# Per-half choice of seven-product pairs in the down projection, with resized activation, weight-sum and residual tiles

A Trainium2 kernel in Tile, reviewed for correctness before it was run.

## The reference

~~~python
import jax, jax.numpy as jnp
from jax import lax
import numpy as np
D_MODEL = 2048
BATCH = 1
SEQ = 256
DEPTH = 1
D_RNN = 2048
N_RNN_BLOCKS = 8
RNN_BLOCK = D_RNN // N_RNN_BLOCKS
CONV_WIDTH = 4
LRU_C = 8.0
N_Q_HEADS = 32
N_KV_HEADS = 4
HEAD_DIM = 64
Q_GROUP = N_Q_HEADS // N_KV_HEADS
WINDOW = 128
ATTN_BLOCK = 128
ROPE_THETA = 10000.0
D_FF = 4 * D_MODEL
RMS_EPS = 1e-6
NEG_INF = -1e30
IN_SPLITS = (D_RNN, D_RNN, N_Q_HEADS * HEAD_DIM, N_KV_HEADS * HEAD_DIM, N_KV_HEADS * HEAD_DIM, D_MODEL, D_MODEL)
IN_OFFSETS = tuple(int(o) for o in np.cumsum(IN_SPLITS)[:-1])
D_IN = int(sum(IN_SPLITS))
kernel_name = "hybrid_rglru_swa_sink_gated_block"
def rmsnorm(x, g):
    xf = x.astype(jnp.float32)
    y = xf * lax.rsqrt(jnp.mean(xf * xf, axis=-1, keepdims=True) + RMS_EPS)
    return (y * g.astype(jnp.float32)).astype(x.dtype)
def rope(x, positions):
    half = HEAD_DIM // 2
    inv_freq = ROPE_THETA ** (-jnp.arange(0, HEAD_DIM, 2, dtype=jnp.float32) / HEAD_DIM)
    ang = positions.astype(jnp.float32)[..., None] * inv_freq
    cos = jnp.cos(ang)[:, :, None, :]
    sin = jnp.sin(ang)[:, :, None, :]
    xf = x.astype(jnp.float32)
    x1, x2 = xf[..., :half], xf[..., half:]
    out = jnp.concatenate([x1 * cos - x2 * sin, x2 * cos + x1 * sin], axis=-1)
    return out.astype(x.dtype)
def causal_depthwise_conv(x, w, b):
    S = x.shape[1]
    xp = jnp.pad(x, ((0, 0), (CONV_WIDTH - 1, 0), (0, 0)))
    y = b
    for k in range(CONV_WIDTH):
        y = y + xp[:, k:k + S] * w[k]
    return y
def rg_lru(x, positions, w_a, b_a, w_x, b_x, lam):
    B, S, _ = x.shape
    xf = x.astype(jnp.float32)
    xb = xf.reshape(B, S, N_RNN_BLOCKS, RNN_BLOCK)
    r = jax.nn.sigmoid(jnp.einsum('bsni,nij->bsnj', xb, w_a.astype(jnp.float32)).reshape(B, S, D_RNN) + b_a)
    i = jax.nn.sigmoid(jnp.einsum('bsni,nij->bsnj', xb, w_x.astype(jnp.float32)).reshape(B, S, D_RNN) + b_x)
    log_a = -LRU_C * r * jax.nn.softplus(-lam.astype(jnp.float32))
    a = jnp.exp(log_a)
    mult = jnp.sqrt(-jnp.expm1(2.0 * log_a))
    reset = (positions == 0)[..., None]
    a = jnp.where(reset, 0.0, a)
    mult = jnp.where(reset, 1.0, mult)
    b = mult * (i * xf)
    def combine(left, right):
        a_l, b_l = left
        a_r, b_r = right
        return a_l * a_r, a_r * b_l + b_r
    _, h = lax.associative_scan(combine, (a, b), axis=1)
    return h.astype(x.dtype)
def sliding_window_sink_attention(q, k, v, sinks):
    B, S = q.shape[0], q.shape[1]
    T = ATTN_BLOCK
    NB = S // T
    scale = HEAD_DIM ** -0.5
    qb = q.reshape(B, NB, T, N_KV_HEADS, Q_GROUP, HEAD_DIM) * scale
    kb = k.reshape(B, NB, T, N_KV_HEADS, HEAD_DIM)
    vb = v.reshape(B, NB, T, N_KV_HEADS, HEAD_DIM)
    pad = ((0, 0), (1, 0), (0, 0), (0, 0), (0, 0))
    kk = jnp.concatenate([jnp.pad(kb, pad)[:, :-1], kb], axis=2)
    vv = jnp.concatenate([jnp.pad(vb, pad)[:, :-1], vb], axis=2)
    scores = jnp.einsum('bnqhgd,bnkhd->bnhgqk', qb, kk).astype(jnp.float32)
    qi = jnp.arange(T)[:, None]
    ki = jnp.arange(2 * T)[None, :]
    dist = qi + T - ki
    band = (dist >= 0) & (dist < WINDOW)
    not_pad = (jnp.arange(NB)[:, None, None] > 0) | (ki >= T)[None]
    valid = (band[None] & not_pad)[None, :, None, None]
    scores = jnp.where(valid, scores, NEG_INF)
    sink = sinks.astype(jnp.float32).reshape(N_KV_HEADS, Q_GROUP)[None, None, :, :, None, None]
    m = jnp.maximum(jnp.max(scores, axis=-1, keepdims=True), sink)
    p = jnp.exp(scores - m)
    denom = jnp.sum(p, axis=-1, keepdims=True) + jnp.exp(sink - m)
    probs = (p / denom).astype(v.dtype)
    out = jnp.einsum('bnhgqk,bnkhd->bnqhgd', probs, vv)
    return out.reshape(B, S, N_Q_HEADS * HEAD_DIM)
def setup_inputs(seed: int = 0) -> dict:
    key = jax.random.key(seed)
    ks = jax.random.split(key, 20)
    f32 = jnp.float32
    L = DEPTH
    def nrm(k, shape, scale):
        return jax.random.normal(k, shape, f32) * scale
    def gain(k):
        return 1.0 + 0.05 * jax.random.normal(k, (L, D_MODEL), f32)
    x = jax.random.normal(ks[0], (BATCH, SEQ, D_MODEL), f32)
    positions = jnp.broadcast_to(jnp.arange(SEQ, dtype=jnp.int32)[None, :], (BATCH, SEQ))
    u = jax.random.uniform(ks[9], (L, D_RNN), f32, 0.9, 0.999)
    a0 = u ** (1.0 / LRU_C)
    lru_lambda = jnp.log(a0) - jnp.log1p(-a0)
    return {
        "x": x,
        "positions": positions,
        "norm_mix_pre": gain(ks[1]),
        "w_in": nrm(ks[2], (L, D_MODEL, D_IN), D_MODEL ** -0.5),
        "conv_w": nrm(ks[3], (L, CONV_WIDTH, D_RNN), CONV_WIDTH ** -0.5),
        "conv_b": nrm(ks[4], (L, D_RNN), 0.01),
        "w_rg_a": nrm(ks[5], (L, N_RNN_BLOCKS, RNN_BLOCK, RNN_BLOCK), RNN_BLOCK ** -0.5),
        "b_rg_a": nrm(ks[6], (L, D_RNN), 0.01),
        "w_rg_x": nrm(ks[7], (L, N_RNN_BLOCKS, RNN_BLOCK, RNN_BLOCK), RNN_BLOCK ** -0.5),
        "b_rg_x": nrm(ks[8], (L, D_RNN), 0.01),
        "lru_lambda": lru_lambda,
        "attn_sinks": nrm(ks[10], (L, N_Q_HEADS), 0.5),
        "w_rnn_proj": nrm(ks[11], (L, D_RNN, D_MODEL), D_RNN ** -0.5),
        "w_attn_proj": nrm(ks[12], (L, N_Q_HEADS * HEAD_DIM, D_MODEL), (N_Q_HEADS * HEAD_DIM) ** -0.5),
        "w_out": nrm(ks[13], (L, D_MODEL, D_MODEL), D_MODEL ** -0.5),
        "norm_mix_post": gain(ks[14]),
        "norm_mlp_pre": gain(ks[15]),
        "w_mlp_up": nrm(ks[16], (L, D_MODEL, D_FF), D_MODEL ** -0.5),
        "w_mlp_down": nrm(ks[17], (L, D_FF, D_MODEL), D_FF ** -0.5),
        "norm_mlp_post": gain(ks[18]),
    }
def reference(x, positions, norm_mix_pre, w_in, conv_w, conv_b, w_rg_a, b_rg_a, w_rg_x, b_rg_x, lru_lambda, attn_sinks, w_rnn_proj, w_attn_proj, w_out, norm_mix_post, norm_mlp_pre, w_mlp_up, w_mlp_down, norm_mlp_post):
    B, S, _ = x.shape
    for l in range(DEPTH):
        h = rmsnorm(x, norm_mix_pre[l])
        proj = h @ w_in[l]
        xr, yr, q, k, v, g_rnn, g_attn = jnp.split(proj, IN_OFFSETS, axis=-1)
        xr = causal_depthwise_conv(xr, conv_w[l], conv_b[l])
        xr = rg_lru(xr, positions, w_rg_a[l], b_rg_a[l], w_rg_x[l], b_rg_x[l], lru_lambda[l])
        y_rnn = xr * jax.nn.gelu(yr)
        q = rope(q.reshape(B, S, N_Q_HEADS, HEAD_DIM), positions)
        k = rope(k.reshape(B, S, N_KV_HEADS, HEAD_DIM), positions)
        v = v.reshape(B, S, N_KV_HEADS, HEAD_DIM)
        y_att = sliding_window_sink_attention(q, k, v, attn_sinks[l])
        mix = jax.nn.sigmoid(g_rnn) * (y_rnn @ w_rnn_proj[l]) + jax.nn.sigmoid(g_attn) * (y_att @ w_attn_proj[l])
        x = x + rmsnorm(mix @ w_out[l], norm_mix_post[l])
        h = rmsnorm(x, norm_mlp_pre[l])
        u = jnp.square(jax.nn.relu(h @ w_mlp_up[l]))
        x = x + rmsnorm(u @ w_mlp_down[l], norm_mlp_post[l])
    return x
_drawn_inputs = setup_inputs
def setup_inputs(seed=0):
    import zlib
    import numpy as np
    out = dict(_drawn_inputs(seed))
    spreads = {}
    factors = {'b_rg_a': 40.888, 'b_rg_x': 23.429, 'attn_sinks': 3.938}
    for name, (base, spread) in spreads.items():
        noise = np.random.default_rng([zlib.crc32(name.encode()), seed]).standard_normal(out[name].shape)
        drawn = base * np.exp(spread * noise) if base else spread * noise
        out[name] = __import__('jax').numpy.asarray(drawn.astype(out[name].dtype))
    for name, factor in factors.items():
        out[name] = (out[name] * factor).astype(out[name].dtype)
    return out
~~~

## The kernel before

This version passed the check below.

Parts that the change does not touch are left out, as marked.

~~~python
import numpy as np
import concourse.bass as bass
import concourse.tile as tile
from concourse import mybir
from concourse.masks import make_identity
F32 = mybir.dt.float32
F32R = mybir.dt.float32r
I32 = mybir.dt.int32
AF = mybir.ActivationFunctionType
ALU = mybir.AluOpType
AX = mybir.AxisListType
P = 128
D = 2048
S = 256
TB = 2
KT = 16
NH, NKV, HD = 32, 4, 64
DFF = 8192
EPS = 1e-6
NEG = -1e30
TWO_PI = 6.283185307179586476925286766559
WRAW, WHALF, T2, HELD = 4, 6, 8, 4
SEVEN = (0, 2, 4, 6, 8, 10, 12, 13)
PAIRS = 16
LENT = range(12, 32, 3)
def two_pi_parts():
    parts, lsb, rest = [], 2.0 ** -3, TWO_PI
    for _ in range(7):
        c = float(np.floor(rest / lsb) * lsb)
        parts.append(c)
        rest -= c
        lsb *= 2.0 ** -6
    return parts
class Ordered:
    def __init__(self, engine, pin):
# ... lines 36 to 39 left out
class Stream:
    def __init__(self, nc, pool, chunks, room, room_t, sums, wide):
        self.nc, self.pool, self.chunks, self.room, self.room_t = nc, pool, chunks, room, room_t
        self.sums, self.wide = sums, wide
        self.raw, self.parts = {}, {}
        self.loan, self.lend = (), None
# ... lines 46 to 50 left out
    def load_to(self, n):
        while self.loaded < min(n, 2 * len(self.chunks)):
            j = self.loaded
            c = slice(j % 2 * 1024, j % 2 * 1024 + 1024)
            if j in self.raw_rooms:
                t = self.raw_rooms.pop(j)
            elif j in self.loan:
                t = self.lend(f"wraw{j}")
            elif j < 2 * EXTRA or j // 2 in self.wide:
                if j % 2 == 0:
                    self.place = self.room(j)
                t = self.place[:, c]
            else:
                t = self.pool.tile([P, 1024], F32, tag="wraw", bufs=WRAW, name=f"wraw{j}")
            self.pin_load(self.nc.sync.dma_start(t, self.chunks[j // 2][:, c]))
            self.raw[j] = t
            self.loaded += 1
    def split_to(self, n):
        while self.split < min(n, 2 * len(self.chunks)):
            j = self.split
            if j // 2 in self.sums:
                self.split_sums(j)
                self.split += 2
# ... lines 74 to 83 left out
    def high(self, src, j):
        hi = self.high_rooms.pop(j, None)
        if hi is None:
            hi = self.pool.tile([P, 1024], F32R, tag="whi", bufs=WHALF, name=f"whi{j}")
        self.pin(self.nc.scalar.copy(hi, src))
        return hi
    def two_parts(self, src, j):
        hi = self.highs.pop(j) if j in self.highs else self.high(src, j)
        lo = self.pool.tile([P, 1024], F32R, tag="wlo", bufs=WHALF, name=f"wlo{j}")
        self.last_low = self.pin(self.nc.vector.tensor_tensor(lo, src, hi.bitcast(F32), ALU.subtract))
        return hi, lo
    def split_sums(self, j):
        self.load_to(j + 2)
        v = Ordered(self.nc.vector, lambda i: self.pin(i))
        a, b = self.raw.pop(j), self.raw.pop(j + 1)
        t, hi, lo = [self.room_t(part, j) for part in ("t", "thi", "tlo")]
        one, two, l, r = t[:, 0:1024], t[:, 1024:1536], slice(0, 512), slice(512, 1024)
        v.tensor_tensor(one.rearrange("p (a b) -> p a b", a=2), b[:, l].unsqueeze(1).to_broadcast([P, 2, 512]),
                        a.rearrange("p (a b) -> p a b", a=2), ALU.add)
        v.tensor_tensor(b[:, l], t[:, l], a[:, r], ALU.add)
        v.tensor_tensor(two, b[:, l], b[:, r], ALU.add)
        ahi, alo = self.two_parts(a, j)
        bhi, blo = self.two_parts(b, j + 1)
        self.pin(self.nc.scalar.copy(hi, t))
        v.tensor_tensor(lo, t, hi.bitcast(F32), ALU.subtract)
        parts = {"B11": (ahi[:, l], alo[:, l]), "B22": (ahi[:, r], alo[:, r]), "T2": (bhi[:, l], blo[:, l]),
                 "B21": (bhi[:, r], blo[:, r])}
        for i, name in enumerate(("T1", "T3", "T4")):
            c = slice(i * 512, i * 512 + 512)
            parts[name] = hi[:, c], lo[:, c]
        self.parts[j] = parts
    def ahead(self, j):
        self.split_to(j + AHEAD)
        more = sum(i in self.wide for i in range(j // 2 + 1, (j + WHALF + WRAW) // 2 + 1))
        self.load_to(max(2 * EXTRA, j + WHALF) + WRAW + (4 if more > 1 else 0))
    def half(self, run_ahead=True):
        j = self.at
        self.at += 1
        if run_ahead:
            self.ahead(j)
        else:
            self.split_to(j + 1)
        return self.parts.pop(j)
    def seven(self):
        j = self.at
        self.at += 2
        self.ahead(j)
        return self.parts.pop(j)
PRIO = 300
WARM = 7
WARM_ON = 4
AHEAD = 6
HELD_LAST = 5
R2_AT = 2
OPEN, OPEN_ROOMS = 6, 4
WARM_NORM = 6
EXTRA = 5
def layer(tc, x, g_cols, pos_t, pos_row, inv_freq, vecs, sinks, gains, w_kv, w_q, w_xy, w_rg, w_g, w_rp, w_ap, w_out,
          w_up, w_dn, out):
    nc = tc.nc
    from contextlib import ExitStack
    ctx = ExitStack()
    enter = ctx.enter_context
    const = enter(tc.tile_pool(name="const", bufs=1))
    wpool = enter(tc.tile_pool(name="w", bufs=2))
    big = enter(tc.tile_pool(name="big", bufs=4))
    ctx_b = ExitStack()
    more = ctx_b.enter_context(tc.tile_pool(name="more", bufs=8, side="right"))
    psa = enter(tc.tile_pool(name="psa", bufs=2, space=bass.MemoryType.PSUM))
# ... lines 153 to 155 left out
    def ordered(*args, **kw):
        return fix(mm(*args, **kw))
    chunks = [w_kv[i] for i in range(4)]
    for g in range(NKV):
        chunks += [w_g[16 + 4 * g + i] for i in range(4)]
        chunks += [w_q[4 * g + i] for i in range(4)]
    def xy_chunks(m):
        return [w_xy[4 * m + i] for i in range(4)] + [w_xy[16 + 4 * m + i] for i in range(4)]
    for m in range(4):
        chunks += xy_chunks(m)
        if m < 2:
            chunks += [w_ap[8 * m + i] for i in range(8)]
        if m < 3:
            chunks += [w_rg[m]]
    chunks += [w_g[i] for i in range(4)] + [w_rg[3]] + [w_g[4 + i] for i in range(4)]
    for j in range(4):
        if j < 2:
            chunks += [w_g[8 + 4 * j + i] for i in range(4)]
        chunks += [w_rp[4 * j + i] for i in range(4)]
    chunks += [w_out[i] for i in range(16)]
    sums, apart, downs = set(), set(), []
    for f in range(2):
        chunks += [w_up[32 * f + i] for i in range(32)]
        for n in range(2):
            downs.append(len(chunks))
            sums.update(len(chunks) + i for i in SEVEN)
            if f == 1:
                apart.update(len(chunks) + i for i in range(1 if n else 3, PAIRS, 2))
            chunks += [w_dn[(2 * f + n) * PAIRS + i] for i in range(PAIRS)]
    def unit(name, dt=F32R, pool=None):
        return (pool or more).tile([P, 4, 2, S], dt, tag="U8", name=name)
    def flat(t):
        return t.rearrange("p a b c -> p (a b c)")
    rooms_t = []
    def room_t(part, j):
        dt = F32 if part == "t" else F32R
        return rooms_t[0].tile([P, 1536], dt, tag=part, bufs=1 if part == "t" else 2, name=f"{part}{j}")
    def room_raw(j):
        return flat(unit(f"wraw{j}", F32, more if j < 2 * EXTRA else big))
    ws = Stream(nc, wpool, chunks, room_raw, room_t, sums, apart)
    def units(name):
        return [unit(f"{name}{i}", F32R, big) for i in range(4)]
    def bank(pool, name):
        return pool.tile([P, 512], F32, tag=pool.name, name=name)
    waiting = []
    def pump(n=1):
        for _ in range(n):
            while waiting:
                try:
# ... lines 205 to 208 left out
    def pair(name):
        pool = pairs[0]
        pairs.append(pairs.pop(0))
        return pool.tile([P, 2, 2, S], F32, tag="pair" + pool.name, name=name)
    def a_pair(acts, out, then=None, ps=None, blocks=(0, 1), mm=mm):
        if ps is None:
            ps = pair("ps")
        parts = [(f, half) + ws.half(False) for f in blocks for half in range(2)]
        for i, (f, half, hi, lo) in enumerate(parts):
            for k in range(8):
                kt = half * 8 + k
                mm(ps[:, f].rearrange("p a b -> p (a b)"), hi[:, k * P : k * P + P],
                   acts[kt // 4][:, kt % 4].rearrange("p a b -> p (a b)"), start=kt == 0, stop=False)
            if i % 2:
                pump()
        n = len(parts)
        for i, (f, half, hi, lo) in enumerate(parts):
            for k in range(8):
                kt = half * 8 + k
                mm(ps[:, f, 1, :], lo[:, k * P : k * P + P], acts[kt // 4][:, kt % 4, 0, :], start=False,
                   stop=kt == KT - 1)
            if i < n - 2:
# ... lines 231 to 238 left out
    def a_sum(ps, out):
        ws.pin(nc.scalar.copy(out, ps[:, :, 1, :]))
        ws.pin(nc.vector.tensor_tensor(out, ps[:, :, 0, :], out, ALU.add))
    def b_step(banks, acts, kt, hi, lo, last, tbs=(0, 1), mm=mm):
        a = acts[kt // 4][:, kt % 4]
        first = kt == 0
        nb = len(banks[tbs[0]])
        for tb in tbs:
            t = slice(tb * P, tb * P + P)
            for n in range(nb):
                mm(banks[tb][n], a[:, 0, t], hi[:, n * 512 : n * 512 + 512], start=first, stop=False)
            for n in range(nb):
                mm(banks[tb][n], a[:, 0, t], lo[:, n * 512 : n * 512 + 512], start=False, stop=False)
            for n in range(nb):
                mm(banks[tb][n], a[:, 1, t], hi[:, n * 512 : n * 512 + 512], start=False, stop=last)
# ... lines 254 to 256 left out
    def b_pass512(acts, name, often=False, mm=mm):
        banks = pair_banks(name)
        for j in range(8):
            hi, lo = ws.half()
            for i in range(2):
                c = slice(i * 512, i * 512 + 512)
                b_step(banks, acts, 2 * j + i, hi[:, c], lo[:, c], 2 * j + i == KT - 1, mm=mm)
            if often or j % 2:
                pump()
        return [b[0] for b in banks]
    order = {}
    def transpose_split(nat, dst, tb, q, ps, fix=lambda i: i):
        t = slice(tb * P, tb * P + P)
        for i in range(4):
            k = 4 * q + i
            fix(nc.tensor.transpose(ps[:, i * P : i * P + P], nat[:, k * P : k * P + P], ident))
        p3 = ps.rearrange("p (a b) -> p a b", a=4)
        hi = dst[q][:, :, 0, t]
        i1 = nc.scalar.copy(hi, p3)
        i2 = nc.vector.tensor_tensor(dst[q][:, :, 1, t], p3, hi.bitcast(F32), ALU.subtract)
        order[tb, q] = i1.ins, i2.ins
    ctx1 = ExitStack()
    pa = ctx1.enter_context(tc.tile_pool(name="pa", bufs=1))
    ctx_ps = ExitStack()
    psm = ctx_ps.enter_context(tc.tile_pool(name="psm", bufs=4, space=bass.MemoryType.PSUM))
    def t2(name, dt=F32):
        return pa.tile([P, 512], dt, tag="t2", bufs=T2, name=name)
    x_nat = [flat(unit(f"x{tb}", F32)) for tb in range(TB)]
    x_v = x.rearrange("(t p) d -> t p d", p=P)
    def quarter(q):
        return slice(q * 512, q * 512 + 512)
    pin = ws.pin = tc.keep_in_program_order
    eps = const.tile([P, 1], F32, name="eps")
    nc.vector.memset(eps, EPS)
    ones = pa.tile([P, P], F32, name="ones")
    nc.vector.memset(ones, 1.0)
    gcol = const.tile([P, KT], F32, name="gcol")
    pin(nc.scalar.dma_start(gcol, g_cols))
    def load_x(tb, half):
        c = slice(half * 1024, half * 1024 + 1024)
        return pin(nc.sync.dma_start(x_nat[tb][:, c], x_v[tb][:, c]))
    ws.pin_load = pin
    load_x(0, 0)
# ... lines 300 to 306 left out
    ident = const.tile([P, P], F32, name="ident")
    st = const.tile([P, 32], F32, name="st")
    sq = const.tile([P, 4, TB, 4], F32, name="sqs")
# ... lines 310 to 327 left out
    def square(tb, q, v=False):
        c = quarter(q)
        if v:
            pin(nc.vector.scalar_tensor_tensor(t2("j"), x_nat[tb][:, c], 1.0, x_nat[tb][:, c], ALU.mult, ALU.mult,
                                               accum_out=sq[:, 0, tb, q : q + 1]))
        else:
            pin(nc.scalar.activation(t2("j"), x_nat[tb][:, c], AF.Square, accum_out=sq[:, 0, tb, q : q + 1]))
    def turn(key, ps, tiles):
        xT[key] = ps
        for i, (tb, k) in enumerate(tiles):
            pin(nc.tensor.transpose(ps[:, i * P : i * P + P], x_nat[tb][:, k * P : k * P + P], ident))
    def act(k, part, t=slice(0, S)):
        return hT[k // 4][:, k % 4, part, t]
    def quad(tb, q, low):
        t = slice(tb * P, tb * P + P)
        for i in range(4):
            k = 4 * q + i
            src = xT[tb, q][:, i * P : i * P + P]
            if low:
                pin(nc.vector.scalar_tensor_tensor(act(k, 1, t), src, gcol[:, k : k + 1], act(k, 0, t).bitcast(F32),
                                                   ALU.mult, ALU.subtract))
            else:
                pin(nc.scalar.activation(act(k, 0, t), src, AF.Copy, scale=gcol[:, k : k + 1]))
    def both(j, low):
        for i in range(2):
            k = 2 * j + i
            src = xT[j][:, i * S : i * S + S]
            if low:
                pin(nc.vector.scalar_tensor_tensor(act(k, 1), src, gcol[:, k : k + 1], act(k, 0).bitcast(F32),
                                                   ALU.mult, ALU.subtract))
            else:
                pin(nc.scalar.activation(act(k, 0), src, AF.Copy, scale=gcol[:, k : k + 1]))
    held = []
    def split(n):
        ws.split_to(n)
        while len(held) < n:
            held.append(ws.half(False))
    def kv_hi(j, tb, parts=(0, 1)):
        t = slice(tb * P, tb * P + P)
        high = ws.highs[j] if j in ws.highs else held[j][0]
        for part in parts:
            for i in range(2):
# ... lines 370 to 436 left out
    pos_i = pa.tile([P, TB], I32, name="pos_i")
    ifr = pa.tile([P, 32], F32, name="ifr")
    sink = pa.tile([P, NH], F32, name="sink")
    vec = pa.tile([P, 8, KT], F32, name="vec")
# ... lines 441 to 445 left out
    mask1 = pa.tile([P, S], F32, name="mask1")
# ... lines 447 to 452 left out
    def small(name, shape, dt=F32):
        return pa.tile(shape, dt, name=name)
# ... lines 455 to 502 left out
    v_sb = pa.tile([P, TB, 256], F32, name="v_sb")
    kT = pa.tile([P, NKV, S], F32, name="kT")
# ... lines 505 to 521 left out
    class Heads:
        def __init__(self, g):
            self.g = g
            self.qT = pa.tile([P, 4, S], F32, tag="qT", bufs=2, name=f"qT{g}")
# ... lines 526 to 537 left out
        def scores(self, tb, j):
            g, w = self.g, P * (1 + tb)
            per = 512 // w
            if j == 0:
                self.room[tb] = flat(unit("s", F32)).rearrange("p (n c) -> p n c", c=512)
                self.stat[tb] = pa.tile([P, 4, 8], F32, tag="stat", bufs=3, name="stat")
# ... lines 544 to 552 left out
        def soft(self, tb, j, both):
            g, w = self.g, P * (1 + tb)
            per = 512 // w
            stat = self.stat[tb]
            def part(t):
                return t.rearrange("p (a b) -> p a b", a=2)[:, :, j * per : j * per + per]
            sk = part(sink[:, 8 * g : 8 * g + 8])
# ... lines 560 to 646 left out
    for g in range(NKV):
        m1.append(pa.tile([P, TB, 512], F32, tag="m1", bufs=4, name=f"m1{g}"))
# ... lines 649 to 684 left out
    GC = 0.044715
    GS = 0.7978845608028654
    def conv(n, xc):
# ... lines 688 to 698 left out
        xs = pa.tile([P, 2, 2, S], F32R, tag="xs", bufs=2, name="xs")
# ... lines 700 to 776 left out
    for m in range(4):
        recur(m)
        if m < 2:
            for i in range(2):
                attn_proj(2 * m + i)
                if m == 0 and i == 0:
                    pump(99)
                    ctx_ps.close()
                    psg = ctx1.enter_context(tc.tile_pool(name="psg", bufs=2, space=bass.MemoryType.PSUM))
                    pairs.append(ctx1.enter_context(tc.tile_pool(name="psa2", bufs=1, space=bass.MemoryType.PSUM)))
# ... lines 787 to 835 left out
    pb = ctx2.enter_context(tc.tile_pool(name="pb", bufs=1))
    psb = ctx2.enter_context(tc.tile_pool(name="psb2", bufs=4, space=bass.MemoryType.PSUM))
    away = ctx2.enter_context(tc.tile_pool(name="away", bufs=1, space=bass.MemoryType.DRAM))
    ctx3 = ExitStack()
    po = ctx3.enter_context(tc.tile_pool(name="po", bufs=1))
    x1 = po.tile([P, TB, D], F32, name="x1")
    og = po.tile([P, TB, D], F32, name="og")
    x1_away = away.tile([TB, P, D], F32, name="x1_away")
    acc_away = away.tile([TB, P, D], F32, name="acc_away")
    for tb in range(TB):
        nc.sync.dma_start(x1[:, tb, :], x_v[tb])
    gp = po.tile([P, D], F32, name="gp")
# ... lines 848 to 851 left out
    def u4(name):
        return pb.tile([P, 1024], F32, tag="u4", bufs=2, name=name)
# ... lines 854 to 876 left out
    def prepare():
# ... lines 878 to 881 left out
        for tb in range(TB):
            for q in range(4):
                c = quarter(q)
                nc.vector.tensor_tensor(xg[tb][:, c], x1[:, tb, c], g2[:, c], ALU.mult)
                yield
    waiting.append(prepare())
    r1 = []
# ... lines 889 to 910 left out
    def root(tb):
        a = st[:, 4 + 2 * tb : 5 + 2 * tb]
        b = st[:, 5 + 2 * tb : 6 + 2 * tb]
        fix(nc.vector.tensor_reduce(a, sq[:, 1, tb, :], AX.X, ALU.add))
        yield
        fix(nc.scalar.activation(b, a, AF.Sqrt, bias=eps, scale=1.0 / D))
        fix(nc.vector.reciprocal(a, b))
        r1.append(a)
        yield
    def normed(tb, q):
        c = quarter(q)
        fix(nc.vector.scalar_tensor_tensor(h2[tb][:, c], h2[tb][:, c], r1[tb], xg[tb][:, c], ALU.mult, ALU.add))
    rooms = {}
    def turn(tb, q):
        for i in range(4):
            k = 4 * q + i
            fix(nc.tensor.transpose(rooms[tb, q][:, i * P : i * P + P], h2[tb][:, k * P : k * P + P], ident))
    def cast(tb, q):
        p3 = rooms[tb, q].rearrange("p (a b) -> p a b", a=4)
        i1 = fix(nc.scalar.copy(h2T[q][:, :, 0, tb * P : tb * P + P], p3))
        order.setdefault((tb, q), [None, None])[0] = i1.ins
    def rest_of(tb, q):
        p3 = rooms[tb, q].rearrange("p (a b) -> p a b", a=4)
        t = slice(tb * P, tb * P + P)
        i2 = fix(nc.vector.tensor_tensor(h2T[q][:, :, 1, t], p3, h2T[q][:, :, 0, t].bitcast(F32), ALU.subtract))
        order[tb, q][1] = i2.ins
    opening = []
    def finish_1(banks, rest):
        first = ws.at
        j = max(ws.split, first + 2)
        for i in range(2):
            room = flat(unit("uphi"))
            for k in range(2):
                ws.high_rooms[j + 2 * i + k] = room[:, k * 1024 : k * 1024 + 1024]
# ... lines 945 to 948 left out
        for q in range(4):
            rooms[0, q] = room[q % 2][:, q // 2].rearrange("p a b -> p (a b)")
        for _ in rest(0, 0):
            pass
# ... lines 953 to 986 left out
        for i in range(2):
            room = flat(unit("upraw", F32))
            for k in range(2):
                ws.raw_rooms[first + OPEN + 2 * i + k] = room[:, k * 1024 : k * 1024 + 1024]
# ... lines 991 to 995 left out
    b_pass1024(mixT, KT, "o1", finish_1)
    highs = [ws.highs[j] if j in ws.highs else ws.parts[j][0] for j in opening]
    front = [pair("ps") for i in range(2)]
    def ahead_of(tb, block, half):
        t = slice(tb * P, tb * P + P)
        hi = highs[2 * block + half]
        dst = front[block // 2][:, block % 2, :, t]
        for k in range(8):
            kt = half * 8 + k
            fix(mm(dst, hi[:, k * P : k * P + P], h2T[kt // 4][:, kt % 4, :, t], start=tb == 0 and kt == 0, stop=False))
    for block in range(3):
        ahead_of(0, block, 0)
    for q in range(4):
        if q == 2:
            fix(nc.scalar.copy(og[:, 1, quarter(3)], held_bank[0]))
        rooms[1, q] = bank(psb, "ptr")
        turn(1, q)
        cast(1, q)
# ... lines 1014 to 1017 left out
        if q < 3:
            ahead_of(0, q, 1)
    for half in range(2):
        for block in range(3):
            ahead_of(1, block, half)
    v, sc = Ordered(nc.vector, fix), Ordered(nc.scalar, fix)
    def residual():
        for tb in range(TB):
            for q in range(4):
                c = quarter(q)
                if q > 1:
                    v.tensor_tensor(og[:, tb, c], og[:, tb, c], gp[:, c], ALU.mult)
                v.scalar_tensor_tensor(x1[:, tb, c], og[:, tb, c], r1[tb], x1[:, tb, c], ALU.mult, ALU.add)
                yield
                sc.activation(og[:, tb, c], x1[:, tb, c], AF.Square, accum_out=sq[:, 2, tb, q : q + 1])
                sc.dma_start(x1_away[tb][:, c], x1[:, tb, c])
        for tb in range(TB):
            yield
            mean = st[:, 8 + 2 * tb : 9 + 2 * tb]
            v.tensor_reduce(mean, sq[:, 2, tb, :], AX.X, ALU.add)
# ... lines 1038 to 1040 left out
    ws.pin = fix
    parts = [ws.half(False) for j in range(OPEN)]
    ws.high_to(ws.at + 4)
    pump(4)
    u_first = u2("u")
    for i, (hi, lo) in enumerate(parts):
        block, half = divmod(i, 2)
        for k in range(8):
            kt = half * 8 + k
            ordered(front[block // 2][:, block % 2, 1, :], lo[:, k * P : k * P + P], h2T[kt // 4][:, kt % 4, 0, :],
                    start=False, stop=kt == KT - 1)
        if i == 3:
            a_sum(front[0], wide(u_first))
        ws.ahead(ws.at - OPEN + 1 + i)
        if i in (1, 2, 4):
            pump()
    ws.lend = u4
    ws.loan = {2 * n + i for n in downs[0:2] for i in LENT}
    o_v = out.rearrange("(t p) d -> t p d", p=P)
    def plain(name, dt=F32R):
        return rooms_t[0].tile([P, 4, 2, S], dt, tag="plain", bufs=(PAIRS - len(SEVEN)) // 2, name=name)
    def evacuate(p, u, dst):
        v.scalar_tensor_tensor(u, u, 0.0, u, ALU.max, ALU.mult)
        if p not in SEVEN:
            sc.copy(dst[:, :, 0, :], wide(u))
            v.tensor_tensor(dst[:, :, 1, :], wide(u), dst[:, :, 0, :].bitcast(F32), ALU.subtract)
            return
        e = u2("e")
        u4, e4 = [t.rearrange("p (a b) -> p a b", a=4) for t in (u, e)]
        v.tensor_tensor(e4[:, 0:2], u[:, 0:P].unsqueeze(1).to_broadcast([P, 2, P]), u4[:, 1:3], ALU.subtract)
        v.tensor_tensor(e4[:, 2], e4[:, 1], u4[:, 1], ALU.subtract)
        v.tensor_tensor(e4[:, 3], e4[:, 2], u4[:, 3], ALU.add)
        for to, of in ((dst[:, :, 0:3], u4[:, 1:4]), (dst[:, :, 3:7], e4)):
            sc.copy(to[:, 0], of)
            v.tensor_tensor(to[:, 1], of, to[:, 0].bitcast(F32), ALU.subtract)
    def product(b, a, w, begun, tail=False):
        for i, (x, y) in enumerate(((0, 0), (0, 1), (1, 0))):
            ordered(b, a[x], w[y], start=not begun and i == 0, stop=tail and i == 2)
    LEFT = {"P1": (0, "B11"), "Q3": (6, "B22"), "P2": (2, "B21"), "P6": (5, "T2"), "Q4": (1, "T4"), "Q5": (4, "T1"),
            "N7": (3, "T3")}
    PLACE = {(0, 0): "Q4", (0, 1): "Cs", (1, 0): "P2", (1, 1): "Q3"}
    def down(f, n, uT, held, order, finish, early):
        two = [pair(f"s{i}") for i in range(2)]
        banks = {name: two[i // 2][:, i % 2].rearrange("p a b -> p (a b)")
                 for i, name in enumerate(("P1", "P6", "Q5", "N7"))}
        banks.update((name, bank(psb, f"d{name}")) for name in ("P2", "Q3", "Q4", "Cs"))
        begun = set()
        def step(p, parts, names):
            for name in names:
                at, n2 = name
                b = PLACE[name]
                for i, (hi, lo) in enumerate(parts):
                    t = slice(at * P, at * P + P)
                    c = quarter(n2)
                    a = uT[p][:, i]
                    product(banks[b], (a[:, 0, t], a[:, 1, t]), (hi[:, c], lo[:, c]), b in begun,
                            p == PAIRS - 1 and i == 1)
                    begun.add(b)
        ready = {}
        for p in range(PAIRS - held):
            if p in SEVEN:
                parts = ws.seven()
                for name, (i, w) in LEFT.items():
                    product(banks[name], (uT[p][:, 0, i], uT[p][:, 1, i]), parts[w], name in begun,
                            p == SEVEN[-1] and name in ("P1", "P6", "Q5", "N7"))
                    begun.add(name)
            else:
                for i in range(2):
                    hi, lo = ws.half()
                    for name in order:
                        at, n2 = name
                        b = PLACE[name]
                        t, c = slice(at * P, at * P + P), quarter(n2)
                        a = uT[p][:, i]
                        product(banks[b], (a[:, 0, t], a[:, 1, t]), (hi[:, c], lo[:, c]), b in begun)
                        begun.add(b)
            if p > 1:
                pump()
        parts = [[ws.half(False) for i in range(2)] for p in range(held)]
        rest_u.clear()
        for name in ((1, 0), (0, 0), (1, 1), (0, 1)):
            ready[name] = u2("t")
        x = ready[0, 0]
        sc.copy(ready[1, 0], banks["P1"])
        v.tensor_tensor(x, banks["P6"], ready[1, 0], ALU.add)
        v.tensor_tensor(ready[1, 1], banks["Q5"], x, ALU.subtract)
        v.tensor_tensor(x, x, banks["N7"], ALU.subtract)
        v.tensor_tensor(ready[0, 1], ready[1, 1], banks["N7"], ALU.add)
        early(ready)
        ws.split_to(ws.at + 2)
        for name in order:
            for i in range(held):
                step(PAIRS - held + i, parts[i], (name,))
            finish(name, banks[PLACE[name]], ready[name])
        ws.ahead(ws.at - 1)
    for f in range(2):
        uT = {}
        rooms = {}
        full = []
        def then(p, u):
            full.append((p, u))
            if f == 0 and p < R2_AT:
                return
            if f == 0 and p == R2_AT:
                pump(99)
                ctx3.close()
                ctx_b.close()
                rooms_t.append(ctx2.enter_context(tc.tile_pool(name="pc", bufs=1, reuse_waits="tile")))
            for q, u in full[:2]:
                if q in SEVEN:
                    uT[q] = rooms_t[0].tile([P, 2, 7, P], F32R, tag="seven", bufs=len(SEVEN), name=f"seven{f}{q}")
                else:
                    i = sum(k not in SEVEN for k in range(q))
                    if i // 2 not in rooms:
                        rooms[i // 2] = plain(f"uT{f}{i // 2}")
                    uT[q] = rooms[i // 2][:, 2 * (i % 2) : 2 * (i % 2) + 2]
                evacuate(q, u, uT[q])
            del full[:2]
        for p in range(PAIRS):
            if f == 0 and p == 0:
                then(0, u_first)
                continue
            u = u2("u")
            if f == 0 and p == 1:
                a_pair(h2T, wide(u), lambda: then(p, u), front[1], (1,), ordered)
            else:
                a_pair(h2T, wide(u), lambda: then(p, u), mm=ordered)
        order = [(1, 1), (1, 0), (0, 0), (0, 1)]
        if f == 0:
            for n in range(2):
                def finish(name, b, t):
# ... lines 1172 to 1174 left out
                    sc.dma_start(acc_away[tb][:, c], t)
                down(f, n, uT, 2, order, finish, lambda ready: None)
            continue
        def back(t, src):
            for half in range(2):
                c = slice(half * 1024, half * 1024 + 1024)
                fix(nc.sync.dma_start(t[:, c], src[:, c]))
                yield
        def back_acc():
            for tb in range(TB):
                yield from back(acc[tb], acc_away[tb])
        def back_x1():
            g = [u2("g") for k in range(2)]
            for k in range(2):
                fix(nc.sync.dma_start(g[k], gains[3][quarter(k)].partition_broadcast(P)))
            yield
            for tb in range(TB):
                for k in range(2):
                    yield
                    c = quarter(k)
                    v.tensor_tensor(acc[tb][:, c], acc[tb][:, c], g[k], ALU.mult)
            for tb in range(TB):
                x1.append(flat(plain(f"x1{tb}", F32)))
                yield from back(x1[tb], x1_away[tb])
        acc = [flat(unit(f"acc{tb}", F32, big)) for tb in range(TB)]
        waiting.append(back_acc())
        g3 = []
        def early(ready):
            for (tb, i), t in ready.items():
                v.tensor_tensor(t, t, acc[tb][:, quarter(2 * n + i)], ALU.add)
            if n == 0:
                return
            g = wpool.tile([P, 1024], F32, tag="wraw", bufs=WRAW, name="g3")
            nc.sync.dma_start(g, gains[3][1024:2048].partition_broadcast(P))
            g3.append(g)
        def away_with(tb, q):
            c = quarter(q)
            g = acc[tb][:, c] if q < 2 else last[tb, q - 2]
            v.scalar_tensor_tensor(x1[tb][:, c], g, r3[tb], x1[tb][:, c], ALU.mult, ALU.add)
            (nc.scalar if q % 2 else nc.sync).dma_start(o_v[tb][:, c], x1[tb][:, c])
        def finish(name, b, t):
            tb, i = name
            q = 2 * n + i
            a = acc[tb][:, quarter(q)]
            v.tensor_tensor(a, b, t, ALU.add)
            if n == 0:
                sc.activation(t, a, AF.Square, accum_out=sq[:, 3, tb, q : q + 1])
                return
            if not spare:
                spare.append(flat(unit("spare", F32, big)))
            sc.activation(spare[0][:, quarter(q)], a, AF.Square, accum_out=sq[:, 3, tb, q : q + 1])
            v.tensor_tensor(t, a, g3[0][:, quarter(i)], ALU.mult)
            last[tb, i] = t
            if i == 1:
# ... lines 1229 to 1233 left out
                v.reciprocal(r, root)
                r3.append(r)
            for q in [(), (0,), (1, 2), (0, 1, 2, 3)][2 * tb + i]:
                away_with(tb if i else 0, q)
        n = 0
        down(f, n, uT, 2, order, finish, early)
        n = 1
        x1 = []
        waiting.append(back_x1())
        last = {}
        spare, r3 = [], []
        down(f, n, uT, 2, [(0, 0), (0, 1), (1, 0), (1, 1)], finish, early)
    ctx2.close()
    ctx.close()
def lay_out(inp):
    def a_type(w):
        k, n = w.shape
        return np.ascontiguousarray(w.reshape(KT, P, n // P, P).transpose(2, 1, 0, 3)).reshape(n // P, P, 2048)
    def b_type(w, cols):
        k, n = w.shape
        per = 2048 // cols
        t = w.reshape(k // (per * P), per, P, n // cols, cols).transpose(3, 0, 2, 1, 4)
        return np.ascontiguousarray(t).reshape(-1, P, 2048)
    def per_channel(v):
        return v.reshape(KT, P).T
    g = lambda name: np.asarray(inp[name])[0]
    w_in = g("w_in")
    xr, yr, q, kv, gg = np.split(w_in, (2048, 4096, 6144, 6656), axis=1)
    rg = np.stack([g("w_rg_a"), g("w_rg_x")])
    rg = rg.reshape(2, 4, 2, 2, P, 256).transpose(1, 4, 2, 0, 3, 5)
    conv = g("conv_w")
    vecs = [per_channel(conv[k]) for k in range(4)]
    vecs += [per_channel(g(n)) for n in ("conv_b", "b_rg_a", "b_rg_x", "lru_lambda")]
    w_dn = g("w_mlp_down")
    def down(w):
        t = b_type(w, 1024).reshape(2, PAIRS, P, 4, 512)
        for i in SEVEN:
            t[:, i] = t[:, i][:, :, [0, 3, 1, 2]]
        return t.reshape(-1, P, 2048)
    pos = np.asarray(inp["positions"]).reshape(TB, P)
    return {
        "x": np.asarray(inp["x"]).reshape(S, D),
        "g_cols": np.ascontiguousarray(per_channel(g("norm_mix_pre"))),
        "pos_t": pos.T,
        "pos_row": pos.reshape(S),
        "inv_freq": (10000.0 ** (-np.arange(0, HD, 2, dtype=np.float64) / HD)).astype(np.float32),
        "vecs": np.concatenate(vecs, axis=1),
        "sinks": g("attn_sinks").reshape(NKV, 4, 2).transpose(0, 2, 1).reshape(NH),
        "gains": np.stack([g(n) for n in ("norm_mix_pre", "norm_mix_post", "norm_mlp_pre", "norm_mlp_post")]),
        "w_kv": b_type(kv, 512),
        "w_q": b_type(q, 512),
        "w_xy": a_type(np.concatenate([xr, yr], axis=1)),
        "w_rg": np.ascontiguousarray(rg).reshape(4, P, 2048),
        "w_g": b_type(gg, 512),
        "w_rp": b_type(g("w_rnn_proj"), 512),
        "w_ap": b_type(g("w_attn_proj"), 512),
        "w_out": b_type(g("w_out"), 1024),
        "w_up": a_type(g("w_mlp_up")),
        "w_dn": np.concatenate([down(w_dn[:4096]), down(w_dn[4096:])]),
    }
def kernel(**inputs):
    import concourse.bacc as bacc
    from concourse.bass_utils import run_bass_kernel_spmd
    arrays = {f"in_{n}": np.ascontiguousarray(a) for n, a in lay_out(inputs).items()}
    nc = bacc.Bacc("TRN2", target_bir_lowering=False, num_devices=1, dynamic_dma_scratch_size=1024)
    args = [nc.dram_tensor(n, a.shape, mybir.dt.from_np(a.dtype), kind="ExternalInput").ap()
            for n, a in arrays.items()]
    args.append(nc.dram_tensor("out_0", (S, D), F32, kind="ExternalOutput").ap())
    with tile.TileContext(nc) as tc:
        layer(tc, *args)
    r = run_bass_kernel_spmd(nc, [arrays], core_ids=[0])
    return r.results[0]["out_0"].reshape(1, S, D)
~~~

## The change

The first half of the MLP should run nine of its sixteen row pairs through the seven-product scheme instead of eight, while the second half keeps its eight. To make room, the weight sums are formed in the memory of their own low part, which removes the separate `t` tile. The plain activations become one tile per pair, and pair 15 of the second half borrows a slot of the `seven` tag. The residual returns in four quarter-size tiles, and the host layout permutes each half of `w_mlp_down` by its own list.

~~~diff
--- before.py
+++ after.py
@@ -19,9 +19,9 @@
 EPS = 1e-6
 NEG = -1e30
 TWO_PI = 6.283185307179586476925286766559
 WRAW, WHALF, T2, HELD = 4, 6, 8, 4
-SEVEN = (0, 2, 4, 6, 8, 10, 12, 13)
+SEVENS = (0, 1, 3, 5, 7, 9, 10, 12, 13), (0, 2, 4, 6, 8, 10, 12, 13)
 PAIRS = 16
 LENT = range(12, 32, 3)
 def two_pi_parts():
     parts, lsb, rest = [], 2.0 ** -3, TWO_PI
@@ -95,9 +95,10 @@
     def split_sums(self, j):
         self.load_to(j + 2)
         v = Ordered(self.nc.vector, lambda i: self.pin(i))
         a, b = self.raw.pop(j), self.raw.pop(j + 1)
-        t, hi, lo = [self.room_t(part, j) for part in ("t", "thi", "tlo")]
+        hi, lo = [self.room_t(part, j) for part in ("thi", "tlo")]
+        t = lo.bitcast(F32)
         one, two, l, r = t[:, 0:1024], t[:, 1024:1536], slice(0, 512), slice(512, 1024)
         v.tensor_tensor(one.rearrange("p (a b) -> p a b", a=2), b[:, l].unsqueeze(1).to_broadcast([P, 2, 512]),
                         a.rearrange("p (a b) -> p a b", a=2), ALU.add)
         v.tensor_tensor(b[:, l], t[:, l], a[:, r], ALU.add)
@@ -177,9 +178,9 @@
     for f in range(2):
         chunks += [w_up[32 * f + i] for i in range(32)]
         for n in range(2):
             downs.append(len(chunks))
-            sums.update(len(chunks) + i for i in SEVEN)
+            sums.update(len(chunks) + i for i in SEVENS[f])
             if f == 1:
                 apart.update(len(chunks) + i for i in range(1 if n else 3, PAIRS, 2))
             chunks += [w_dn[(2 * f + n) * PAIRS + i] for i in range(PAIRS)]
     def unit(name, dt=F32R, pool=None):
@@ -187,10 +188,9 @@
     def flat(t):
         return t.rearrange("p a b c -> p (a b c)")
     rooms_t = []
     def room_t(part, j):
-        dt = F32 if part == "t" else F32R
-        return rooms_t[0].tile([P, 1536], dt, tag=part, bufs=1 if part == "t" else 2, name=f"{part}{j}")
+        return rooms_t[0].tile([P, 1536], F32R, tag=part, bufs=2, name=f"{part}{j}")
     def room_raw(j):
         return flat(unit(f"wraw{j}", F32, more if j < 2 * EXTRA else big))
     ws = Stream(nc, wpool, chunks, room_raw, room_t, sums, apart)
     def units(name):
@@ -1057,12 +1057,14 @@
     ws.lend = u4
     ws.loan = {2 * n + i for n in downs[0:2] for i in LENT}
     o_v = out.rearrange("(t p) d -> t p d", p=P)
     def plain(name, dt=F32R):
-        return rooms_t[0].tile([P, 4, 2, S], dt, tag="plain", bufs=(PAIRS - len(SEVEN)) // 2, name=name)
-    def evacuate(p, u, dst):
+        return rooms_t[0].tile([P, 2, 2, S], dt, tag="plain", bufs=PAIRS - len(SEVENS[0]), name=name)
+    def seven(name):
+        return rooms_t[0].tile([P, 2, 7, P], F32R, tag="seven", bufs=len(SEVENS[0]), name=name)
+    def evacuate(p, u, dst, sevens):
         v.scalar_tensor_tensor(u, u, 0.0, u, ALU.max, ALU.mult)
-        if p not in SEVEN:
+        if p not in sevens:
             sc.copy(dst[:, :, 0, :], wide(u))
             v.tensor_tensor(dst[:, :, 1, :], wide(u), dst[:, :, 0, :].bitcast(F32), ALU.subtract)
             return
         e = u2("e")
@@ -1097,13 +1099,13 @@
                             p == PAIRS - 1 and i == 1)
                     begun.add(b)
         ready = {}
         for p in range(PAIRS - held):
-            if p in SEVEN:
+            if p in SEVENS[f]:
                 parts = ws.seven()
                 for name, (i, w) in LEFT.items():
                     product(banks[name], (uT[p][:, 0, i], uT[p][:, 1, i]), parts[w], name in begun,
-                            p == SEVEN[-1] and name in ("P1", "P6", "Q5", "N7"))
+                            p == SEVENS[f][-1] and name in ("P1", "P6", "Q5", "N7"))
                     begun.add(name)
             else:
                 for i in range(2):
                     hi, lo = ws.half()
@@ -1134,9 +1136,8 @@
             finish(name, banks[PLACE[name]], ready[name])
         ws.ahead(ws.at - 1)
     for f in range(2):
         uT = {}
-        rooms = {}
         full = []
         def then(p, u):
             full.append((p, u))
             if f == 0 and p < R2_AT:
@@ -1146,16 +1147,16 @@
                 ctx3.close()
                 ctx_b.close()
                 rooms_t.append(ctx2.enter_context(tc.tile_pool(name="pc", bufs=1, reuse_waits="tile")))
             for q, u in full[:2]:
-                if q in SEVEN:
-                    uT[q] = rooms_t[0].tile([P, 2, 7, P], F32R, tag="seven", bufs=len(SEVEN), name=f"seven{f}{q}")
+                if q in SEVENS[f]:
+                    uT[q] = seven(f"seven{f}{q}")
+                elif f and q == PAIRS - 1:
+                    uT[q] = seven(f"uT{f}{q}").rearrange("p a b c -> p (a b c)")[:, 0:1024]
+                    uT[q] = uT[q].rearrange("p (a b c) -> p a b c", a=2, b=2)
                 else:
-                    i = sum(k not in SEVEN for k in range(q))
-                    if i // 2 not in rooms:
-                        rooms[i // 2] = plain(f"uT{f}{i // 2}")
-                    uT[q] = rooms[i // 2][:, 2 * (i % 2) : 2 * (i % 2) + 2]
-                evacuate(q, u, uT[q])
+                    uT[q] = plain(f"uT{f}{q}")
+                evacuate(q, u, uT[q], SEVENS[f])
             del full[:2]
         for p in range(PAIRS):
             if f == 0 and p == 0:
                 then(0, u_first)
@@ -1193,10 +1194,14 @@
                     yield
                     c = quarter(k)
                     v.tensor_tensor(acc[tb][:, c], acc[tb][:, c], g[k], ALU.mult)
             for tb in range(TB):
-                x1.append(flat(plain(f"x1{tb}", F32)))
-                yield from back(x1[tb], x1_away[tb])
+                for half in range(2):
+                    t = flat(plain(f"x1{tb}{half}", F32))
+                    c = slice(half * 1024, half * 1024 + 1024)
+                    fix(nc.sync.dma_start(t, x1_away[tb][:, c]))
+                    x1.extend(t[:, i * 512 : i * 512 + 512] for i in range(2))
+                    yield
         acc = [flat(unit(f"acc{tb}", F32, big)) for tb in range(TB)]
         waiting.append(back_acc())
         g3 = []
         def early(ready):
@@ -1209,10 +1214,11 @@
             g3.append(g)
         def away_with(tb, q):
             c = quarter(q)
             g = acc[tb][:, c] if q < 2 else last[tb, q - 2]
-            v.scalar_tensor_tensor(x1[tb][:, c], g, r3[tb], x1[tb][:, c], ALU.mult, ALU.add)
-            (nc.scalar if q % 2 else nc.sync).dma_start(o_v[tb][:, c], x1[tb][:, c])
+            r = x1[4 * tb + q]
+            v.scalar_tensor_tensor(r, g, r3[tb], r, ALU.mult, ALU.add)
+            (nc.scalar if q % 2 else nc.sync).dma_start(o_v[tb][:, c], r)
         def finish(name, b, t):
             tb, i = name
             q = 2 * n + i
             a = acc[tb][:, quarter(q)]
@@ -1264,11 +1270,11 @@
     conv = g("conv_w")
     vecs = [per_channel(conv[k]) for k in range(4)]
     vecs += [per_channel(g(n)) for n in ("conv_b", "b_rg_a", "b_rg_x", "lru_lambda")]
     w_dn = g("w_mlp_down")
-    def down(w):
+    def down(w, f):
         t = b_type(w, 1024).reshape(2, PAIRS, P, 4, 512)
-        for i in SEVEN:
+        for i in SEVENS[f]:
             t[:, i] = t[:, i][:, :, [0, 3, 1, 2]]
         return t.reshape(-1, P, 2048)
     pos = np.asarray(inp["positions"]).reshape(TB, P)
     return {
@@ -1288,9 +1294,9 @@
         "w_rp": b_type(g("w_rnn_proj"), 512),
         "w_ap": b_type(g("w_attn_proj"), 512),
         "w_out": b_type(g("w_out"), 1024),
         "w_up": a_type(g("w_mlp_up")),
-        "w_dn": np.concatenate([down(w_dn[:4096]), down(w_dn[4096:])]),
+        "w_dn": np.concatenate([down(w_dn[4096 * f : 4096 * f + 4096], f) for f in range(2)]),
     }
 def kernel(**inputs):
     import concourse.bacc as bacc
     from concourse.bass_utils import run_bass_kernel_spmd
~~~

## The check

The check is the build for the chip, then a run in the instruction-level simulator with its race detector on. The run must end, and the outputs must be finite and agree with the reference within bounds. The ways it can end:

A. it passes
B. a data race: two accesses to the same memory (SBUF, PSUM or DRAM) that nothing orders, a PSUM bank conflict among them
C. a semaphore race: a wait that different increments can meet, or an increment or clear that is not ordered with a wait and can change what the wait sees
D. deadlock or hang: instructions wait on each other for ever, whether the build finds the cycle, the simulator stops, or the run times out
E. NaN or inf turns up in an output or on the way
F. wrong values: finite, but they differ from the reference by more than the check allows
G. a read of memory that was never written or still holds another tile's data, or an access out of bounds
H. the build refuses the kernel: no space, an operand or instruction that the hardware rules do not allow, or a check of the builder such as low-precision accumulation
I. the chip stops the program with an error

## The review, before the run

**Space.** The old `pc` pool held 6144 B of `t`, 4 × 6144 of `thi`/`tlo`, 4 × 8192 of `plain` and 8 × 7168 of `seven`, or 120832 B per partition. The new one holds 24576 + 7 × 4096 + 9 × 7168 = 117760 B. It fits.

**Slot counts.** For f=0 the plain pairs are 2, 4, 6, 8, 11, 14, 15, which is seven, and there are nine sevens. For f=1 the plain pairs are 1, 3, 5, 7, 9, 11, 14, which is seven, and the sevens are eight plus pair 15. Both match `bufs`. Pair 15's view is 1024 of 1792 elements, reshaped to [P,2,2,256], as `step` and `evacuate` expect.

**Sums in place.** `t = lo.bitcast(F32)` is read by the scalar copy into `hi` and then overwritten by `v.tensor_tensor(lo, t, hi.bitcast(F32), ALU.subtract)`. Input and output patterns are identical, and the last write is F32R. A small doubt remains whether a builder check objects to the earlier F32 writes.

**Sums in flight.** `split_to(j + AHEAD)` reaches three pairs from a seven. From the odd half of a plain pair it reaches three pairs past that pair. Neither window of the new list holds more than two sums, so `thi`/`tlo` with two slots suffice: pair 3 reuses pair 0's slot, 5 reuses 1's, 10 reuses 7's and 13 reuses 10's. All those products are issued earlier. A seventh `whi` tile appears at pairs 2, 4 and 6, as it did at odd pairs before. It waits only for products whose operands already exist.

**Products.** Pair 0 opens and pair 13 closes the seven-only banks for both f. `LEFT`, `PLACE` and the `begun` flags still agree. The host permutation uses `SEVENS[f]`, as `sums` does.

**Residual return.** `x1[4 * tb + q]` matches the order in which quarters are appended. The four loads come at pumps 6 to 9 (p = 7 to 10), when the slots of pairs 1, 3, 5 and 7 have had their last reads issued.

**Scratch for u and e: the place of least trust.** `u4` has `tag="u4", bufs=2` and 1024 columns. The body of `u2` is not shown. `rest_u.clear()` before the four `u2("t")` calls, and `ws.lend = u4`, suggest that `u2` hands out the two halves of a `u4` tile and keeps the rest in `rest_u`. The ring then holds four 512-column pieces but frees them only two at a time.

For f=0, `then` holds back pairs 0 and 1 until p = 2, then evacuates `full[:2]`.

- Old call order: u0, u1, u2, e0, u3, e2. The tiles are T0 = (u0, u1), T1 = (u2, e0), T2 = (u3, e2). T2 is first written at pair 3's `a_sum`, after both evacuations that read T0. Starting on an odd half would already have blocked the old version at e0, so u0 begins a tile.
- New call order: pair 1 is also a seven, so the calls are u0, u1, u2, e0, e1, u3. Now T2 = (e1, u3).

T2's first write is `v.tensor_tensor(e4[:, 0:2], u[:, 0:P]...)` in the evacuation of pair 1. That instruction reads u1, which lies in T0.

T1 still holds u2, which is not evacuated until `then(3)`, so T2 can only take T0's slot. T0 is released only after this instruction and the later reads of u1. The write therefore waits for its own tile's predecessor, which waits for the write. With `v` kept in program order by `fix`, no reordering helps, and the builder should report a slot deadlock.

The later adjacent sevens 9, 10 and 12, 13 are safe, because each is evacuated as soon as its own `u` is ready. The exposure is only at the held-back start. If `u2` had four independent slots, u0's slot would be free for e1.

Chances: A 0.22, B 0.01, C 0.01, D 0.68, E 0.01, F 0.02, G 0.01, H 0.04, I 0.00.

Forecast: D

## The result

The version deadlocked.

~~~text
DeadlockException: Deadlock detected!
Tile wraw470_11395 (needed by I-11396, InstDMACopy from kernel.py::65) is waiting for a slot of tag 'U8' of pool 'big' (bufs=4); all of that tag's slots are held by h2T0_6222, h2T1_6223, h2T2_6224, h2T3_6225.
Tile wraw292_7308 (needed by I-7309, InstDMACopy from kernel.py::65) is waiting for a slot of tag 'wraw' of pool 'w' (bufs=4); all of that tag's slots are held by wraw288_7186, wraw289_7192, wraw290_7246, wraw291_7260.
Tile e_7296 (needed by I-7297, InstTensorTensor from kernel.py::39) is waiting for a slot of tag 'u4' of pool 'pb' (bufs=2); all of that tag's slots are held by u_7053, u_7194.
If the tiles on a line above must be live at the same time, raise bufs= for their tag or give some of them another tag.
  line 1308, in kernel: with tile.TileContext(nc) as tc:
~~~

## Why

**The fault.** The change puts pair 1 in the seven list of the first half: `SEVENS = (0, 1, 3, 5, 7, 9, 10, 12, 13), ...`, where the old list began `(0, 2, ...`. A pair in that list needs a scratch tile in `evacuate`, namely `e = u2("e")`. The scratch tag was left at `tag="u4", bufs=2`.

The start of f=0 is special. `then` returns early while `p < R2_AT`, so pairs 0 and 1 stay unevacuated until p = 2. At that point `full` holds pairs 0, 1 and 2, and `for q, u in full[:2]` evacuates only 0 and 1.

**Who holds what.** The body of `u2` is left out. The tool's `e_7296` of tag `u4`, with two holders both named `u`, fits `u2` handing out halves of a `u4` tile. In code order:

- `u_7053` carries u0 and u1.
- `u_7194` carries u2 and e0.
- `e_7296` is begun by e1. The waiter is thus third in code order, behind both holders.

The first write to `e_7296` is `v.tensor_tensor(e4[:, 0:2], u[:, 0:P]...)`, which reads u1. The remaining reads of u1 follow it in code, so `u_7053` cannot be released before I-7297. `u_7194` still holds u2, whose evacuation comes later still, in `then(3)`. Both holders need work that stands behind the waiter, and the waiter needs one of their slots.

**The numbers agree.** If numbers follow code order, `evacuate` issues seven instructions from the first write to e, 7297 to 7303. Splitting one weight half then takes two tiles and two instructions, 7304 to 7307. The load of `wraw292` follows as 7308 and 7309. Only one evacuation fits after `e_7296`, so it is pair 1's and not pair 0's.

`w_up` starts at chunk 136, which is half 272. With four halves per pair, p = 2 covers 280 to 283. `load_to` reaches index j + 9 here, so `wraw292` belongs to j = 283, the last half of that trip.

**The other two lines are knock-on.** `wraw288` to `wraw291` were loaded before `wraw292`. By the count above, the split of `wraw288` stands in code just behind the blocked vector work. `wraw470` is chunk 235, pair 3 of the last `w_dn` run but one. It waits for h2T, which the up products still need.

**Old version.** Pair 1 was plain and took no `e`. The calls ran u0, u1 | u2, e0 | u3, e2, and the third tile was first written after pair 1's evacuation. Adjacent sevens are not the fault in themselves: 12 and 13 were adjacent before and passed.

**Repair.** None is shown. The smallest keeps pair 1 plain, for example `(0, 2, 3, 5, 7, 9, 10, 12, 13)` for the first half (not run). The tiles become u0, u1 | u2, e0 | u3, e2 | e3, u4. When e3 begins, u2 and e0 are both finished, so a slot comes free. The counts stay nine and seven, and by the split-ahead reach no more than two sums are open at once. This removes the cycle rather than hiding it.

Raising `u4` to `bufs=3` would also break it (not run). It costs 4096 B per partition against the 3072 B that the `pc` pool saves, and whether that fits is not shown.

**Not involved.** The report names nothing in the in-place `t = lo.bitcast(F32)`, the resized `plain` and `seven` tags, the quarter-wise `x1` or the host permutation. No run cleared them either, and the build did not finish, so a further fault behind this one is not excluded.

## On a chip

The build stops at the exit of `tile.TileContext(nc)`, so no program exists that could reach a chip. By the code, the objection holds at the grain of whole tiles: with two slots, e1's tile would have to take the slot that holds u1, which the same instruction and later ones read, or the slot that holds u2, which is not yet evacuated. Which bytes e1 itself would overwrite is not shown, since the body of `u2` is left out; if the halves go out in the same order each time, e1 in the first of these slots would fall on u0, whose evacuation precedes it in code.

## The review in hindsight

The review was right in letter and cause. The decisive step was listing the `u2` calls in code order for the old and the new list, then asking which tile each holds: "Now T2 = (e1, u3)" and "T0 is released only after this instruction and the later reads of u1."

The body of `u2` was not visible. The review inferred pairing by halves from `rest_u` and `tag="u4", bufs=2`. It then used the passing old version to fix the starting half: "Starting on an odd half would already have blocked the old version at e0, so u0 begins a tile." The tool's holders, two tiles named `u` and a waiter named `e`, are what that list predicts.

It also separated the held-back start from the later adjacent pairs, which kept it from blaming adjacency. It stated the condition under which it would be wrong, four independent slots. No real flaw shows in the argument.

## What to carry to other kernels

When a change moves an item into a class that needs extra scratch, recount the scratch tag at the places where work is held back and released in a batch, not only in the steady state. Write down the allocations in code order, with the pieces that share a tile. Then ask of each new tile whether its first write reads the very tile whose slot it must take. A tile that carries two pieces is freed only after the last use of both.
